# Pooling mixer, two feed-forward blocks and three-branch attention over paged caches

A Trainium2 kernel in raw Bass, and a series of changes to it. Each change is traced through the code, then its result is given.

The kernel takes 256 prompt tokens and 64 sample tokens through a windowed pooling mixer, a feed-forward block, key, value and query projections, compressed, selected and window attention, and a second feed-forward block. Each engine has its own hand-written instruction stream, and named semaphores carry every order between streams and loads. The sync queue streams weight panels and cache pages into SBUF, the scalar, vector and Pool engines split operands into high and low parts, and the tensor engine accumulates products in eight PSUM banks. Many SBUF buffers are views at fixed offsets in shared regions such as `X`, `Z` and `HID`, so a load into one view has to wait until the earlier views of those bytes are finished. Cache compression multiplies the rows of 16 pages, `rowsK` and then `rowsV`, by the weights `w1K` and `w1V`.

## The inputs

The reference program's inputs, by name, type and shape:

~~~text
x_prompt: float32 [1, 256, 2048]
x_sample: float32 [8, 8, 2048]
state_pool: float32 [1, 8, 15, 2048]
cache_cmp_kv: float32 [20, 128, 2, 4, 128]
cache_slc_kv: float32 [20, 128, 2, 4, 128]
state_win_kv: float32 [8, 256, 2, 4, 128]
page_table: int32 [8, 2]
norms: float32 [2, 4, 2048]
w_pool: float32 [1, 4, 512, 512]
pool_scale: float32 [1, 2048]
kv_norm: float32 [2048]
w_kv: float32 [2048, 3072]
cmp_pos: float32 [2, 32, 128]
cmp_w1: float32 [2, 32, 128, 128]
cmp_b1: float32 [2, 128]
cmp_w2: float32 [2, 128, 128]
w_q: float32 [1, 2048, 2096]
w_o: float32 [1, 2048, 2048]
rel_bias: float32 [32, 16]
w_ffn_in: float32 [2, 2048, 11264]
w_ffn_out: float32 [2, 5632, 2048]
~~~

## The kernel

This version passes the check below. Parts that the changes do not touch are left out, as marked.

~~~python
from contextlib import ExitStack
import numpy as np
import concourse.bass as bass
from concourse import mybir
F32 = mybir.dt.float32
F32R = mybir.dt.float32r
I32 = mybir.dt.int32
ALU = mybir.AluOpType
ACT = mybir.ActivationFunctionType
AX = mybir.AxisListType
P = 128
D = 2048
KT = D // P
SEQ, DB, DS = 256, 8, 8
NS = DB * DS
NT = SEQ + NS
PAST = 256
PAGE = 128
NPG = PAST // PAGE
DFF = 5632
HT = DFF // P
NQ = 4
HQ = HT // NQ
BUF = 15
EXT_P = BUF + SEQ
EXT_B = BUF + DS
EXT = EXT_P + DB * EXT_B
NG = 4
GC = KT // NG
NH, NKV, HD = 16, 4, 128
GQ = NH // NKV
NBR = 3
NBUCK = 32
CB, CS = 32, 16
NCMP = (PAST - CB) // CS + 1
NSUB = PAST // CS
NROW = (NKV - 1) * (NT // CS) + NSUB
EPS = 1e-6
SCALE = HD ** -0.5
NEG = -1e30
NEW = NS
PW = KT * P
PO = HQ * P
P_POOL, P_FFN0 = 0, NG
PER_Q = 2 * HQ + KT
P_KV = P_FFN0 + NQ * PER_Q
N_KVT = NBR * 2 * NKV
P_Q = P_KV + N_KVT
N_QT = NH + 1
P_WO = P_Q + N_QT
P_FFN1 = P_WO + KT
TOFF = KT - NG
C_ID, C_IM, C_HS, C_INV, C_RV = 0, 128, 192, 192 + 3 * 128, 192 + 3 * 128 + NG * NT
C_N = C_RV + 1
G_POOL, G_KV = 8, 9
NE = SEQ + PAST + DS - 1
NL = PAST + SEQ - P + DS
def plan_sbuf(nc):
# ... lines 59 to 64 left out
    used = {}
    def at(name, where, shape, dt=F32, off=None):
        n = int(np.prod(shape[1:])) * 4
        start = used.get(where, 0) if off is None else off
        used[where] = start + (n + 31) // 32 * 32
        return nc.alloc_sbuf_tensor_at(name, list(shape), dt, offset=region[where] + start)
    at.used = used
    return at
SW_S = PAST + NEW
SPANS_P = ((0, NCMP), (16, P), (144, P), (272, NCMP), (288, SEQ), (544, SEQ))
NC4 = NKV * NCMP
SPANS_S = ((0, NC4), (64, SW_S), (64 + SW_S, SW_S))
def rep(ap, n):
    return ap.unsqueeze(1).broadcast_to([ap.shape[0], n, ap.shape[1]])
def spread(ap, n):
    return ap.unsqueeze(2).broadcast_to([ap.shape[0], ap.shape[1], n])
def pick(ap, off, step, n, w):
    return ap[:, off:off + n * step].rearrange("p (n s) -> p n s", n=n)[:, :, 0:w]
def build(nc, x, st, gains, consts, onehot, rel, w_pool, w_in0, w_in1, w_out0, w_out1, w_kv, w_q, w_o, flips,
          cmp_data, cmp_w1, cmp_pos, cmp_b1, cmp_w2, slc_k, slc_kv, win_k, win_kv, pages,
          y_out, pool_p_out, pool_s_out, kv_out, win_out):
    at = plan_sbuf(nc)
# ... lines 87 to 101 left out
    NP_ALL = DB * NPG
    rowsK = (at("rowsK0", "LO", [P, NP_ALL // 2, CS, 32], off=0), at("rowsK1", "RAW", [P, NP_ALL // 2, CS, 32], off=0))
    w1K = at("w1K", "Y", [P, CB, P], off=0)
    sq_all = at("sq_all", "X", [P, 4, GC * NT], off=0)
    hg_front = at("hg_front", "HI", [P, 3 * GC, NT], off=0)
    hg_back = at("hg_back", "X", [P, GC, NT], off=(KT + GC) * NT * 4)
    w_rawX = at("w_rawX", "X", [P, PW], off=KT // 2 * NT * 4)
    rowsV = at("rowsV", "HID", [P, NP_ALL, CS, 32], off=0)
    stS = at("stS", "X", [P, KT, DB, BUF], off=2 * KT * NT * 4 - KT * DB * BUF * 4)
    w1V = at("w1V", "Z", [P, CB, P], off=0)
    sub1 = at("sub1", "Z", [P, DB * NKV, NSUB])
    brow = at("brow", "Z", [P, P])
    winA = at("winA", "Z", [P, GC, EXT], off=0)
    winB = at("winB", "Z", [P, GC, EXT])
    inv = at("inv", "Z", [P, NG, CS])
    w1Kp = at("w1Kp", "RAW", [P, CB, P], off=0)
    w1Vp = at("w1Vp", "Z", [P, CB, P], off=0)
# ... lines 119 to 124 left out
    SW = 832
    sc = at("sc", "Z", [P, 3, SW], off=0)
    pT = at("pT", "Z", [P, 2, 1024])
    biasSC = at("biasSC", "Z", [P, NC4], off=CB * P * 4 + 2080)
    cst = at("cst", "S", [P, C_INV])
    few = at("few", "S", [P, 8])
    rv, epsc, epsr, b1, b1e = few[:, 0:1], few[:, 1:2], few[:, 2:3], few[:, 3:5], few[:, 5:7]
# ... lines 132 to 144 left out
    trow = at("trow", "Z", [NH, NE], off=CB * P * 4)
    pos = at("pos", "S", [P, 2, CB])
    w2 = at("w2", "S", [P, 2, P])
    hcS = at("hcS", "S", [P, 2, DB * NKV * NCMP])
# ... lines 149 to 161 left out
    neg = at("neg", "S", [P, 3, 6])
    tot = at("tot", "S", [P, 3, 6])
    rec = at("rec", "S", [P, 3, 6])
    pgs = at("pgs", "S", [1, NP_ALL], I32)
    ident = cst[:, C_ID:C_ID + P]
    row_dram = nc.dram_tensor("bias_by_distance", (NH, NL), F32, kind="Internal").ap()
    bias_dram = nc.dram_tensor("bias_rows", (NH, P, NL), F32, kind="Internal").ap()
    ps = nc.alloc_psum_tensor("ps", [P, 8, 512], F32)
    STAT = 7
    def group_banks(c):
        return 1 - c % 2, 2, 3, 4
    def r_post(c):
        return ps[:, c % 2, 0:NT]
    sem = nc.alloc_semaphore
    x_in, const_in, st_in = [sem("x_in%d" % n) for n in range(4)], sem("const_in"), sem("st_in")
    cmp_half = sem("cmp_half")
    inv_in, w1K_in, sqx_made, x_sum = sem("inv_in"), [sem("w1K_in0"), sem("w1K_in1")], sem("sqx_made"), sem("x_sum")
    gain_in, pos_in = sem("gain_in"), sem("pos_in")
    pages_in, cmpK_in = sem("pages_in"), [sem("cmpK_in0"), sem("cmpK_in1")]
    w1V_in, cmpV_in = sem("w1V_in"), [sem("cmpV_in0"), sem("cmpV_in1")]
    raw_in = [sem("raw_in0"), sem("raw_in1")]
    w1Vp_in, w1Kp_in, oh_in, trow_out = sem("w1Vp_in"), sem("w1Kp_in"), sem("oh_in"), sem("trow_out")
    row_out = sem("row_out")
    bias_in, bias_s_in = sem("bias_in"), sem("bias_s_in")
    pastK_in, pastV_in = sem("pastK_in"), sem("pastV_in")
    states_out, rows_out, win_stored, y_stored = sem("states_out"), sem("rows_out"), sem("win_stored"), sem("y_stored")
    hi_made, lo_made, tile_made = sem("hi_made"), sem("lo_made"), sem("tile_made")
    bank_read = [sem("bank_read0"), sem("bank_read1")]
    hid_hi_made, hid_made, y_zero = sem("hid_hi_made"), sem("hid_made"), sem("y_zero")
    set_made, acc_made = sem("set_made"), sem("acc_made")
    sq_made, stat_made, root_made, r_made = (sem(n) for n in ("sq_made", "stat_made",
                                                                       "root_made", "r_made"))
    yn_made, h_made, hacc_made, hg_made = sem("yn_made"), sem("h_made"), sem("hacc_made"), sem("hg_made")
    y_pool, y_dve = sem("y_pool"), sem("y_dve")
    xhi_made, x_made, x_used = sem("xhi_made"), sem("x_made"), sem("x_used")
    silu_made, sgr_made = sem("silu_made"), sem("sgr_made")
    st_set, ext_made, ext_saved = sem("st_set"), sem("ext_made"), sem("ext_saved")
    mix_made, mixhi_made, mix_ready = sem("mix_made"), sem("mixhi_made"), sem("mix_ready")
    cmp_sum, cmp_pre, cmp_hid, kc_sum, kc_made = (sem(n) for n in ("cmp_sum", "cmp_pre", "cmp_hid", "kc_sum",
                                                                   "kc_made"))
# ... lines 202 to 218 left out
    UNITS = NH + DB
    BY_POOL = [i for i in range(KT) if i % 2 == 0 or i in (3, 7)]
    sub1p = sub0[:, 8:8 + NKV, :]
    def by_tokens(t, g):
        t = t[:, g * GC:(g + 1) * GC, :] if t.shape[1] == KT else t
        return t[:, :, 0:SEQ], t[:, :, SEQ:NT].rearrange("p c (b j) -> p c b j", b=DB)
    def by_positions(t, g):
        t = t[:, g * GC:(g + 1) * GC, :] if t.shape[1] == KT else t
        return t[:, :, BUF:EXT_P], t[:, :, EXT_P:EXT].rearrange("p c (b j) -> p c b j", b=DB)[:, :, :, BUF:EXT_B]
    def bias_at(u):
        return (u + NH // 2) % NH
    def unit(p):
        b, k = divmod(p, 3)
        return NH + b if k == 1 else 2 * b + k // 2
    def place(u):
        return 3 * (u - NH) + 1 if u >= NH else 3 * (u // 2) + 2 * (u % 2)
    def is_sample(p):
        return 0 <= p < UNITS and unit(p) >= NH
    ext_s = ext[:, :, EXT_P:EXT].rearrange("p c (b j) -> p c b j", b=DB)
    def tiles_before(c, half):
        if isinstance(half, int):
            n = c + 2 * half
            return n * GC if n <= NG else n + TOFF
        return half * 2 + (c + TOFF)
    @block.sync
    def _(sp):
# ... lines 245 to 255 left out
        def across(c, src, s):
            slot = (c + s) % 2
            sp.wait_ge(lo_made, c + s - 1)
            sp.dma_start(w_raw[:, slot, :].rearrange("p (n w) -> p n w", n=GC),
                         src[0:GC, :, s * GC * P:(s + 1) * GC * P].rearrange("n p w -> p n w")).then_inc(raw_in[slot], 16)
        def ffn(c, w_in, w_out, first=0):
            def outs(q19, q16):
                with sp.Fori(0, KT // 2) as i:
                    for j in range(2):
                        panel(c + 2 * HQ + j, q19 + i, w_out[q16 + i * 2 + j], PO)
            for s in range(first, GC):
                across(c, w_in, s)
            with sp.Fori(2, HQ) as i:
                for j in range(2):
                    panel(c + j, i, w_in[i * 2 + j], PW)
            outs(0, 0)
            with sp.Fori(1, NQ) as q:
                with sp.Fori(0, HQ) as i:
                    for j in range(2):
                        panel(c + j, q * (PER_Q // 2) + i, w_in[q * (2 * HQ) + i * 2 + j], PW)
                outs(q * (PER_Q // 2), q * KT)
        def page(p):
            return sp.value_load(pgs[0:1, p:p + 1], min_val=0, max_val=cmp_data.shape[1] - 1)
        sp.dma_start(pgs[:, :], pages[:, :]).then_inc(pages_in, 16)
        for i in range(4):
            sp.dma_start(h[:, i * GC:(i + 1) * GC, :], x[:, i * GC:(i + 1) * GC, :]).then_inc(x_in[i], 16)
        sp.dma_start(pos[:, :, :], cmp_pos[:, :, :]).then_inc(pos_in, 16)
        sp.dma_start(w1K[:, 0:CS, :], cmp_w1[0, :, 0:CS, :]).then_inc(w1K_in[0], 16)
        sp.wait_ge(pages_in, 16)
        half = NP_ALL // 2
        for p in range(half):
            if p == half // 2:
                sp.dma_start(stS[:, :, :, :], st[:, :, :, :]).then_inc(st_in, 16)
            sp.dma_start(rowsK[0][:, p, :, :], cmp_data[0, page(p)]).then_inc(cmpK_in[0], 16)
        sp.dma_start(w1K[:, CS:CB, :], cmp_w1[0, :, CS:CB, :]).then_inc(w1K_in[1], 16)
        sp.dma_start(inv[:, :, :], consts[:, C_INV:C_RV].rearrange("p (g t) -> p g t", g=NG)[:, :, 0:CS]).then_inc(inv_in, 16)
        for p in range(half):
            sp.dma_start(rowsK[1][:, p, :, :], cmp_data[0, page(half + p)]).then_inc(cmpK_in[1], 16)
        sp.wait_ge(stat_made, 1)
        sp.dma_start(w_rawX[:, :], w_pool[0]).then_inc(raw_in[0], 16)
        sp.dma_start(cst[:, :], consts[:, 0:C_INV]).then_inc(const_in, 16)
        sp.dma_start(rv[:, :], consts[:, C_RV:C_RV + 1], allow_slow_non_contiguous=True).then_inc(const_in, 16)
        sp.dma_start(b1[:, :], cmp_b1[:, :]).then_inc(const_in, 16)
        sp.dma_start(w2[:, :, :], cmp_w2[:, :, :]).then_inc(const_in, 16)
        sp.dma_start(tab[0:NBUCK, :], rel[:, :]).then_inc(const_in, 16)
        sp.wait_ge(lo_made, 1)
        sp.dma_start(w_rawX[:, :], w_pool[1]).then_inc(raw_in[1], 16)
        sp.wait_ge(cmp_sum, 1)
        panel(2, 0, w_pool[2], PW)
        panel(3, 0, w_pool[3], PW)
        sp.wait_ge(mix_made, NG)
        sp.dma_start(w1V[:, :, :], cmp_w1[1]).then_inc(w1V_in, 16)
        sp.wait_ge(mix_ready, NG)
        sp.wait_ge(states_out, 32)
        for p in range(NP_ALL):
            if p == half:
                across(P_FFN0, w_in0, 0)
                across(P_FFN0, w_in0, 1)
            if p < half and p % 2:
                continue
            sp.dma_start(rowsV[:, p, :, :], cmp_data[1, page(p)]).then_inc(cmpV_in[p // half], 16)
        ffn(P_FFN0, w_in0, w_out0, 2)
        for s in range(GC):
            across(P_KV, w_kv, s)
        with sp.Fori(2, N_KVT // 2) as i:
            for j in range(2):
                panel(P_KV + j, i, w_kv[i * 2 + j], PW)
        section(P_Q, N_QT, w_q, PW)
        sp.wait_ge(trow_sum, 1)
        sp.dma_start(w1Vp[:, :, :], cmp_w1[1]).then_inc(w1Vp_in, 16)
        sp.wait_ge(bank_read[(P_Q - 1) % 2], (P_Q - 1 + TOFF) // 2 + 1)
        sp.wait_ge(bank_read[P_Q % 2], (P_Q - 2 + TOFF) // 2 + 1)
        t = bias_dram.tensor
        sp.wait_ge(trow_out, 16 * (NH // 2))
        sp.dma_start(bias_s[:, :], bass.AP(t, DS - 1, [[P * NL, NH], [NL - 1, DS], [1, PAST + DS]])).then_inc(bias_s_in, 16)
        def bias_half(n):
            h0 = n * (NH // 2)
            sp.dma_start(biasP[:, bias_at(h0):bias_at(h0) + NH // 2, :],
# ... lines 334 to 340 left out
        def load_keys(b):
            if b:
                sp.wait_ge(s_made, place(NH + b - 1) + 1)
            for p in range(NPG):
                sp.dma_start(pastK[:, 0, :, p * PAGE:(p + 1) * PAGE], slc_k[page(b * NPG + p)]).then_inc(pastK_in, 16)
            sp.dma_start(pastK[:, 1, :, :], win_k[b]).then_inc(pastK_in, 16)
        def load_values(b):
            if b:
                sp.wait_ge(o_made, place(NH + b - 1) + 1)
            for p in range(NPG):
                sp.dma_start(pastV[:, 0, p, :], slc_kv[page(b * NPG + p), :, 1, :]).then_inc(pastV_in, 16)
            sp.dma_start(pastV[:, 1, :, :], win_kv[b, :, 1, :].rearrange("(t p) n -> p t n", p=P)).then_inc(pastV_in, 16)
        load_keys(0)
# ... lines 354 to 369 left out
        for i in range(0, KT, 2):
# ... lines 371 to 373 left out
            sp.dma_start(y_out[:, i:i + 2, :], h[:, i:i + 2, :]).then_inc(y_stored, 16)
        sp.wait_ge(states_out, 32)
        sp.wait_ge(rows_out, 16 * DB)
        sp.wait_ge(win_stored, 16 * DB)
        sp.wait_ge(y_stored, 16 * KT // 2)
    @block.scalar
    def _(act):
        A = nc.scalar.activation
        def hi_split(c, half, width=PW, src=None):
            slot = c % 2
            src = w_raw[:, slot, 0:width] if src is None else src
            act.wait_ge(raw_in[slot], half * 16 + 16 * (c // 2 + 1))
            if not isinstance(half, int) or c + 2 * half >= 2:
                act.wait_ge(tile_made, tiles_before(c - 1, half))
            nc.scalar.copy(w_hi[:, slot, 0:width], src).then_inc(hi_made, 1)
        def tile_wait(c, half):
            act.wait_ge(tile_made, half * 2 + (c + TOFF + 1))
# ... lines 391 to 397 left out
        def sqrt_table():
            A(epsr[:, :], epsc[:, :], ACT.Sqrt)
        def rms_root(m):
            act.wait_ge(stat_made, m + 1)
            A(root[:, :], ps[:, STAT, 0:NT], ACT.Sqrt, bias=epsc[:, 0:1], scale=1.0 / D).then_inc(root_made, 1)
        def x_high(k, g, i):
            A(x_hi[:, i, :], h[:, i, :], ACT.Copy, scale=gn[:, g, i:i + 1]).then_inc(xhi_made, 1)
# ... lines 405 to 410 left out
        def gelu(n, c, dst):
            act.wait_ge(cmp_pre, n + 1)
            act.wait_ge(b1_made, c + 1)
            A(dst.rearrange("p (a s) -> p a s", s=NCMP), sub0[:, 0:dst.shape[1] // NCMP, 0:NCMP],
              ACT.Gelu_apprx_tanh, bias=b1e[:, c:c + 1]).then_inc(cmp_hid, 1)
        def ffn(c, m, next_width, free=lambda: None, after=lambda: None):
            def gate(half, i):
                act.wait_ge(bank_read[c % 2], half + ((c + TOFF) // 2 + 1))
                A(sg[:, :], sg[:, :], ACT.Silu).then_inc(silu_made, 1)
            def up(half, i):
                act.wait_ge(bank_read[(c + 1) % 2], half + ((c + 1 + TOFF) // 2 + 1))
                nc.scalar.copy(hid_hi[:, i, :], hb[:, :]).then_inc(hid_hi_made, 1)
            def pair(q19, i, w):
                half = q19 + i
                gate(half, i)
                hi_split(c + 2, half, w)
                up(half, i)
                hi_split(c + 3, half, w)
            def out_steps(q19, w_last):
                with act.Fori(0, KT // 2 - 1) as i:
                    for j in range(2):
                        hi_split(c + 2 * HQ + 2 + j, q19 + i, PO)
                if w_last:
                    for j in range(2):
                        hi_split(c + 2 * HQ + KT + j, q19, w_last)
            free()
            gate(0, 0)
            up(0, 0)
            hi_split(c + 6, 0)
            gate(1, 1)
            up(1, 1)
            gate(2, 2)
            up(2, 2)
            hi_split(c + 7, 0)
            after()
            with act.Fori(3, HQ - 1) as i:
                pair(0, i, PW)
            pair(0, HQ - 1, PO)
            out_steps(0, PW)
            with act.Fori(1, NQ - 1) as q:
                with act.Fori(0, HQ - 1) as i:
                    pair(q * (PER_Q // 2), i, PW)
                pair(q * (PER_Q // 2), HQ - 1, PO)
                out_steps(q * (PER_Q // 2), PW)
            q19 = (NQ - 1) * (PER_Q // 2)
            with act.Fori(0, HQ - 1) as i:
                pair(q19, i, PW)
            pair(q19, HQ - 1, PO)
            o = c + 2 * HQ + 2 * q19
            def next_split(i):
                if i < KT - 2:
                    hi_split(o + i + 2, 0, PO)
                elif next_width and i == KT - 2:
                    hi_split(o + i + 2, 0, next_width)
            sqrt_table()
            squares(m, y, lambda i: act.wait_ge(bank_read[(o + i) % 2], (o + i + TOFF) // 2 + 1), next_split)
        def post_and_pre(a, m, k, g, c):
            rms_root(m)
            hi_split(c + 1, 0)
            for i in range(KT):
                act.wait_ge(h_made, KT * a + i + 1)
                x_high(k, g, i)
                A(y[:, i, :], h[:, i, :], ACT.Copy, scale=gn[:, g, i:i + 1]).then_inc(hg_made, 1)
                if i == 9:
                    hi_split(c + 2, 0)
                if i == 13:
                    hi_split(c + 3, 0)
            squares_pre(a, 0, 8)
            hi_split(c + 4, 0)
            squares_pre(a, 8, KT)
            hi_split(c + 5, 0)
            rms_root(m + 1)
        act.dma_start(gn[:, :, :], gains[:, :, :]).then_inc(gain_in, 16)
        act.wait_ge(set_made, 1)
        sqrt_table()
        def hg(i):
            return hg_front[:, i, :] if i < 3 * GC else hg_back[:, i - 3 * GC, :]
        def gained(lo, hi):
            for i in range(lo, hi):
                A(hg(i), h[:, i, :], ACT.Copy, scale=gn[:, 0, i:i + 1]).then_inc(hgx_made, 1)
        def histories(lo, hi):
            nc.scalar.copy(ext_s[:, lo:hi, :, 0:BUF], stS[:, lo:hi, :, :]).then_inc(st_set, 1)
        for q in range(4):
            act.wait_ge(x_in[q], 16)
            nc.scalar.square(sq_all[:, q, :], h[:, q * GC:(q + 1) * GC, :].rearrange("p c t -> p (c t)")).then_inc(sqx_made, 1)
        act.wait_ge(gain_in, 16)
        gained(0, 2 * GC)
        rms_root(0)
        gained(2 * GC, 3 * GC)
        act.wait_ge(st_in, 16)
        histories(0, GC)
        def save_states(g):
            c = slice(g * GC, (g + 1) * GC)
            act.wait_ge(ext_made, (1, 2, 4, 3)[g])
            nc.scalar.copy(stP[:, c, :], ext[:, c, SEQ:EXT_P])
            nc.scalar.copy(stS[:, c, :, :], ext_s[:, c, :, DS:EXT_B]).then_inc(ext_saved, 1)
        def mix_high(g):
            act.wait_ge(mix_made, g + 1)
            for dst, src in zip(by_tokens(x_hi, g), by_positions(ext, g)):
                last = nc.scalar.copy(dst, src)
            last.then_inc(mixhi_made, 1)
        def pool_tile(n):
            act.wait_ge(tile_made, n + 1)
            A(y[:, n, :], ps[:, n % 2, 0:NT], ACT.Copy, scale=gn[:, G_POOL, n:n + 1]).then_inc(bank_read[n % 2], 1)
        def square_y(i):
            act.wait_ge(bank_read[i % 2], i // 2 + 1)
            if i >= 2:
                act.wait_ge(acc_made, i)
            nc.scalar.square(sq[:, i % 2, :], y[:, i, :]).then_inc(sq_made, 1)
# ... lines 520 to 528 left out
        save_states(3)
        save_states(2)
        hi_split(1, 0, src=w_rawX[:, :])
        pool_tile(0)
        act.wait_ge(lo_made, 2)
        mix_high(2)
        for n in range(1, GC):
            pool_tile(n)
        hi_split(2, 0)
        for n in range(GC):
            pool_tile(GC + n)
            square_y(n)
        hi_split(3, 0)
        pool_tile(2 * GC)
        mix_high(3)
        for n in range(1, GC):
            pool_tile(2 * GC + n)
            square_y(GC + n - 1)
        act.wait_ge(pages_in, 16)
        act.wait_ge(mix_ready, NG)
        act.wait_ge(states_out, 32)
        for p in range(1, NP_ALL // 2, 2):
            at_page = act.value_load(pgs[0:1, p:p + 1], min_val=0, max_val=cmp_data.shape[1] - 1)
            act.dma_start(rowsV[:, p, :, :], cmp_data[1, at_page]).then_inc(cmpV_in[0], 16)
        for i in range(2 * GC - 1, KT):
            square_y(i)
        hi_split(P_FFN0, 0)
        gelu(0, 0, hcS[:, 0, :])
        sqrt_table()
        post_and_pre(0, 1, 0, 2, P_FFN0)
        ffn(P_FFN0, 3, PW, after=lambda: gelu(1, 1, hcS[:, 1, :]))
        post_and_pre(1, 3, 1, G_KV, P_KV)
        hi_split(P_KV + 6, 0)
        hi_split(P_KV + 7, 0)
        with act.Fori(3, N_KVT // 2 - 1) as i:
            for j in range(2):
                hi_split(P_KV + 2 + j, i)
        hi_split(P_Q, 0)
        for i in range(KT):
            if i < KT - 1:
                act.wait_ge(x_used, i + 1)
            else:
# ... lines 571 to 579 left out
        def copy_vP(n):
            act.wait_ge(vt_sum, n + 1)
            nc.scalar.copy(vP[:, n // 2, n % 2, :], ps[:, 4 + n, :]).then_inc(vt_made, 1)
# ... lines 583 to 604 left out
        def out_high(p):
# ... lines 606 to 609 left out
            else:
                o = SEQ + (u - NH) * DS
                act.wait_ge(oN_sum, u - NH + 1)
                nc.scalar.copy(x_hi[:, :, o:o + DS], ps[:, bank, P:2 * P].rearrange("p (h i) -> p h i", h=NH)).then_inc(ohi_made, 1)
        def page(p):
            return act.value_load(pgs[0:1, p:p + 1], min_val=0, max_val=slc_kv.shape[0] - 1)
        def out_rows(p):
            act.wait_ge(o_made, p + 1)
            nc.scalar.copy(oN[:, :], ps[:, 6 + p % 2, 0:P]).then_inc(oN_made, 1)
            b = unit(p) - NH + 1
            if b < DB:
                act.wait_ge(o_made, place(NH + b - 1) + 1)
                for n in range(NPG):
                    act.dma_start(pastV[:, 0, n, :], slc_kv[page(b * NPG + n), :, 1, :]).then_inc(pastV_in, 16)
                act.dma_start(pastV[:, 1, :, :], win_kv[b, :, 1, :].rearrange("(t p) n -> p t n", p=P)).then_inc(pastV_in, 16)
        for s in range(UNITS + 4):
# ... lines 626 to 649 left out
    def _(dve):
        V = nc.vector
# ... lines 652 to 662 left out
        def tile_wait(c, half):
            dve.wait_ge(tile_made, half * 2 + (c + TOFF + 1))
# ... lines 665 to 674 left out
            def t_add(i):
                return ps[:, STAT - i % 2 * lag, 0:NT]
# ... lines 677 to 705 left out
        def last_norm(a, m, g):
# ... lines 707 to 713 left out
            for i in range(KT):
                j = mine.index(i) % 2 if i in mine else 0
                dst = t_add[j] if i in mine else y[:, i, :]
                if i in mine and mine.index(i) >= 2:
                    dve.wait_ge(y_dve, mine.index(i) - 1)
                V.scalar_tensor_tensor(out=dst, in0=y[:, i, :], scalar=gn[:, g, i:i + 1], in1=r_post(0),
# ... lines 720 to 724 left out
        V.memset(tab[NBUCK:NBUCK + 1, :], NEG).then_inc(tab_made, 1)
        dve.wait_ge(sqx_made, 2)
        link(V.tensor_tensor(sq_all[:, 0, :], sq_all[:, 0, :], sq_all[:, 1, :], ALU.add))
        dve.wait_ge(sqx_made, 3)
        link(V.tensor_tensor(sq_all[:, 0, :], sq_all[:, 0, :], sq_all[:, 2, :], ALU.add))
        dve.wait_ge(sqx_made, 4)
        link(V.tensor_tensor(sq_all[:, 1, :], sq_all[:, 0, :], sq_all[:, 3, :], ALU.add))
        link(V.tensor_tensor(sq_all[:, 3, 0:2 * NT], sq_all[:, 1, 0:2 * NT], sq_all[:, 1, 2 * NT:4 * NT], ALU.add))
# ... lines 733 to 743 left out
        def mix_low(g):
            if g == 2:
                dve.wait_ge(states_out, 32)
            dve.wait_ge(mixhi_made, g + 1)
            for dst, high, src in zip(by_tokens(x_lo, g), by_tokens(x_hi, g), by_positions(ext, g)):
                last = V.tensor_tensor(dst, src, high.bitcast(F32), ALU.subtract)
            last.then_inc(mix_ready, 1)
        def blocks(t):
            return t[:, :, 0:EXT_P], t[:, :, EXT_P:EXT].rearrange("p c (b j) -> p c b j", b=DB)
        def window_sums(g, between=lambda n: None):
            w = 2 ** (g + 1)
            src, bufs = ext[:, g * GC:(g + 1) * GC, :], (winA, winB)
            if g == 0:
                dve.wait_ge(inv_in, 16)
            else:
                dve.wait_ge(mix_made, g)
# ... lines 760 to 769 left out
            first = total[:, :, 0:w - 1]
            V.scalar_tensor_tensor(out=first, in0=first, scalar=float(w), in1=rep(inv[:, g, 0:w - 1], GC),
                                   op0=ALU.mult, op1=ALU.mult)
            full = rep(inv[:, g, CS - 1:CS].broadcast_to([P, DB * DS]), GC).rearrange("p c (b j) -> p c b j", b=DB)
            link(V.tensor_tensor(total_s, total_s, full, ALU.mult))
            dve.wait_ge(ext_saved, (1, 2, 4, 4)[g])
            V.scalar_tensor_tensor(out=x_, in0=total, scalar=1.0 / w, in1=x_, op0=ALU.mult, op1=ALU.subtract)
            V.tensor_tensor(x_s, total_s, x_s, ALU.subtract).then_inc(mix_made, 1)
        def cmp_join(n, bank, nseq, pages_apart):
# ... lines 779 to 787 left out
            else:
                V.tensor_copy(sub0[:, 0:nseq, :], pick(ps[:, bank, :], 0, NT // CS, NKV, NSUB))
                last = V.tensor_copy(sub1p[:, 0:nseq, :], pick(ps[:, bank, :], P, NT // CS, NKV, NSUB))
            link(last)
            s1 = sub1 if pages_apart else sub1p
            V.tensor_tensor(sub0[:, 0:nseq, 0:NCMP], sub0[:, 0:nseq, 0:NCMP], s1[:, 0:nseq, 1:NSUB],
                            ALU.add).then_inc(cmp_pre, 1)
        def bias_rows(c, bank):
            dve.wait_ge(brow_sum, c + 1)
            V.tensor_copy(brow[:, :], ps[:, bank, 0:P]).then_inc(brow_made, 1)
# ... lines 798 to 838 left out
        def ffn(c, next_width, after=lambda: None):
            def pair(q19, i, w, banks=(c % 2, (c + 1) % 2), first=True, second=True):
                half = q19 + i
                n = pairs_before(c, q19, i)
                tile_wait(c, half)
                V.tensor_tensor(sg[:, :], ps[:, banks[0], 0:NT], r[:, :], ALU.mult).then_inc(bank_read[c % 2], 1)
                if first:
                    lo_split(c + 2, half, w)
                dve.wait_ge(silu_made, n)
                V.tensor_tensor(sg[:, :], sg[:, :], r[:, :], ALU.mult).then_inc(sgr_made, 1)
                tile_wait(c + 1, half)
                dve.wait_ge(sgr_made, n)
                dve.wait_ge(hid_made, n)
                V.tensor_tensor(hb[:, :], sg[:, :], ps[:, banks[1], 0:NT], ALU.mult).then_inc(bank_read[(c + 1) % 2], 1)
                if second:
                    lo_split(c + 3, half, w)
                else:
                    dve.wait_ge(bank_read[(c + 1) % 2], half + ((c + 1 + TOFF) // 2 + 1))
            def pairs_before(c_, q19, i):
                base = 1 if c_ == P_FFN0 else 1 + HT
                if isinstance(q19, int):
                    return i + (base + (q19 // (PER_Q // 2)) * HQ)
                return i + q_reg[0] * HQ + base
            def outs(q19, w_last, n_last=2):
                o = c + 2 * HQ
                def one(j, i, n):
                    tile_wait(o + j, q19 + i)
                    V.tensor_tensor(y[:, n, :], y[:, n, :], ps[:, (o + j) % 2, 0:NT], ALU.add).then_inc(bank_read[(o + j) % 2], 1)
                with dve.Fori(0, KT // 2 - 1) as i:
                    for j in range(2):
                        one(j, i, i * 2 + j)
                        lo_split(o + 2 + j, q19 + i, PO)
                for j in range(2):
                    one(j, KT // 2 - 1, KT - 2 + j)
                    if w_last and j < n_last:
                        lo_split(o + 2 + j, q19 + (KT // 2 - 1), w_last)
            q_reg = [0]
            dve.wait_ge(y_zero, 1 if c == P_FFN0 else 2)
            tile_wait(c + 3, 0)
            pair(0, 0, PW, group_banks(c)[0:2], False, False)
            lo_split(c + 6, 0)
            pair(0, 1, PW, group_banks(c)[2:4], False, False)
            pair(0, 2, PW, first=False)
            after()
            with dve.Fori(3, HQ - 1) as i:
                pair(0, i, PW)
            pair(0, HQ - 1, PO)
            outs(0, PW)
            with dve.Fori(1, NQ - 1) as q:
                q_reg[0] = q
                with dve.Fori(0, HQ - 1) as i:
                    pair(q * (PER_Q // 2), i, PW)
                pair(q * (PER_Q // 2), HQ - 1, PO)
                outs(q * (PER_Q // 2), PW)
            q19 = (NQ - 1) * (PER_Q // 2)
            with dve.Fori(0, HQ - 1) as i:
                pair(q19, i, PW)
            pair(q19, HQ - 1, PO)
            outs(q19, next_width, 1)
# ... lines 898 to 950 left out
        n0 = len(range(P + CB - 1, SEQ, CS))
        V.tensor_copy(biasC[:, 0, :, 0:n0], biasP[:, :, P + CB - 1:SEQ:CS]).then_inc(bias_made, 1)
        dve.wait_ge(bias_made, 1)
        crow_copy(1, 0)
# ... lines 955 to 976 left out
        def scores_s(p):
            b, s3, a = unit(p) - NH, p % 3, 2 * (p % 2)
            W = PAST + NEW
# ... lines 980 to 1053 left out
    def _(pool):
        G = nc.gpsimd
# ... lines 1056 to 1070 left out
        def ffn(m):
            base = a_pairs[0]
            def pair(i, before):
                pool.wait_ge(hid_hi_made, i + before + 1)
                G.tensor_tensor(hid_lo[:, i, :], hb[:, :], hid_hi[:, i, :].bitcast(F32),
                                ALU.subtract).then_inc(hid_made, 1)
            with pool.Fori(0, NQ) as q:
                with pool.Fori(0, HQ) as i:
                    pair(i, q * HQ + base)
                b = q + (0 if m == 3 else NQ)
                pool.dma_start(win_out[b], win_kv[b, DS:PAST].rearrange("t c n -> t (c n)")).then_inc(win_stored, 16)
            a_pairs[0] += HT
            if m == 3:
                pool.wait_ge(cmp_pre, 2)
                pool.dma_start(oh[:, :], onehot[:, :]).then_inc(oh_in, 16)
            add_squares(m)
# ... lines 1087 to 1089 left out
        G.memset(ext[:, :, 0:BUF], 0.0).then_inc(set_made, 1)
        pool.wait_ge(ext_saved, NG)
        pool.dma_start(pool_p_out[:, :, :], stP[:, :, :]).then_inc(states_out, 16)
        pool.dma_start(pool_s_out[:, :, :, :], stS[:, :, :, :]).then_inc(states_out, 16)
        add_squares(1)
        x_lows(0, 0)
# ... lines 1096 to 1116 left out
        for p in range(UNITS):
# ... lines 1118 to 1127 left out
            else:
                W = PAST + NEW
# ... lines 1130 to 1142 left out
    def _(pe):
        M = nc.tensor.matmul
        T = nc.tensor.transpose
        def tile(c, half, kt, xh, xl, ready=None, used=None):
# ... lines 1147 to 1153 left out
            for k in range(kt):
# ... lines 1155 to 1159 left out
                last = M(out, wl, xh[:, k, :], start=False, stop=(k == kt - 1))
                if used and k < kt - 1:
                    last.then_inc(used, 1)
            last.then_inc(tile_made, 1)
        def stay_warm(n):
            for _ in range(n):
                M(ps[:, 5, 0:P], ones[:, :], ones[:, :], start=True, stop=True)
# ... lines 1167 to 1173 left out
                    def at_tile(w, n):
                        return w[:, slot, (n * GC + kk) * P:(n * GC + kk + 1) * P]
# ... lines 1176 to 1185 left out
            def sums(k):
                if k == 4:
                    pre_sum(m)
# ... lines 1189 to 1200 left out
        def x_ready(k):
            return lambda i: pe.wait_ge(x_made, 16 * k + i + 1)
        def ffn(c, k, m, hid_before):
            def quarter(q19, hid_need):
                def hidden(k):
                    if k == 0:
                        pe.wait_ge(hid_made, hid_need)
                    if k == HQ - 1:
                        pe.wait_ge(hid_made, hid_need + 1)
                with pe.Fori(0, KT // 2) as i:
                    for j in range(2):
                        tile(c + 2 * HQ + j, q19 + i, HQ, hid_hi, hid_lo, None if j else hidden)
            group(c, k)
            after_group(c, m)
            with pe.Fori(3, HQ) as i:
                for j in range(2):
                    tile(c + j, i, KT, x_hi, x_lo)
            quarter(0, hid_before + HQ)
            with pe.Fori(1, NQ) as q:
                with pe.Fori(0, HQ) as i:
                    for j in range(2):
                        tile(c + j, q * (PER_Q // 2) + i, KT, x_hi, x_lo)
                quarter(q * (PER_Q // 2), q * HQ + (hid_before + HQ))
        def compress(bank, w1, rows, half, j):
            w = NP_ALL * 16
            return M(ps[:, bank + j // CS, half * w:(half + 1) * w], w1[:, j, :], rows[:, :, j % CS, :],
                     start=(j % CS == 0), stop=(j % CS == CS - 1))
        def pos_bias(bank, c, w1):
            for j in range(CB):
                q = slice(32 * (j % 4), 32 * (j % 4) + 32)
                last = M(ps[q, bank, 0:P], pos[:, c, j:j + 1].broadcast_to([P, 32]), w1[:, j, :],
                         start=(j < 4), stop=(j >= CB - 4))
            last.then_inc(brow_sum, 1)
        def turn_bias(bank, c):
            pe.wait_ge(brow_made, c + 1)
            M(ps[:, bank, P:P + 1], brow[:, :], ones[:, 0:1], start=True, stop=True).then_inc(b1_sum, 1)
        pe.wait_ge(set_made, 1)
        pe.wait_ge(x_sum, 1)
        M(ps[:, STAT, 0:NT], ones[:, :], acc[:, :], start=True, stop=True).then_inc(stat_made, 1)
        pe.wait_ge(w1K_in[0], 16)
        pe.wait_ge(cmpK_in[0], 16 * (NP_ALL // 2))
        for j in range(CS):
            compress(2, w1K, rowsK[0], 0, j)
        pe.wait_ge(w1K_in[1], 16)
        for j in range(CS, CB):
            last = compress(2, w1K, rowsK[0], 0, j)
        last.then_inc(cmp_half, 1)
        pe.wait_ge(pos_in, 16)
        pos_bias(4, 0, w1K)
        pe.wait_ge(cmpK_in[1], 16 * (NP_ALL // 2))
        for j in range(CB):
            last = compress(2, w1K, rowsK[1], 1, j)
        last.then_inc(cmp_sum, 1)
        turn_bias(4, 0)
        for g in range(NG):
            pe.wait_ge(lo_made, g + 1)
            pe.wait_ge(mix_ready, g + 1)
            for n in range(GC):
                t = g * GC + n
                if t >= 2:
                    pe.wait_ge(bank_read[t % 2], t // 2)
                for k in range(GC):
                    o = (n * GC + k) * P
                    wh, wl = w_hi[:, g % 2, o:o + P], w_lo[:, g % 2, o:o + P]
                    M(ps[:, t % 2, 0:NT], wh, x_hi[:, g * GC + k, :], start=(k == 0), stop=False)
                    M(ps[:, t % 2, 0:NT], wh, x_lo[:, g * GC + k, :], start=False, stop=False)
                    last = M(ps[:, t % 2, 0:NT], wl, x_hi[:, g * GC + k, :], start=False, stop=(k == GC - 1))
                last.then_inc(tile_made, 1)
# ... lines 1269 to 1271 left out
        def values(half, lo, hi):
            n = NP_ALL // 2
            pe.wait_ge(cmpV_in[half], 16 * n)
            for j in range(lo, hi):
                last = compress(5, w1V, rowsV[:, half * n:(half + 1) * n, :, :], half, j)
            return last
        values(0, 0, 20)
# ... lines 1279 to 1285 left out
        acc_sum(3)
        stay_warm(18)
        group(P_KV, 1)
        after_group(P_KV, 4)
# ... lines 1290 to 1304 left out
        def crow_part(c, w1, lo, hi):
            halves = w1[:, :, :].rearrange("p (a j) f -> p a j f", a=2)
            for j in range(lo, hi):
                rows = kvT[:, c * NKV:(c + 1) * NKV, :].rearrange("p h t -> p (h t)")[:, j:j + NROW * CS - CS + 1:CS]
                last = M(ps[0:NROW, 2 + c, 0:2 * P], rows, halves[:, :, j, :], start=(j == 0), stop=(j == CS - 1))
            return last
        def turn_sums(n, c):
# ... lines 1312 to 1322 left out
        pe.wait_ge(w1Vp_in, 16)
        crow_part(1, w1Vp, 0, CS).then_inc(crow_sum, 1)
        pe.wait_ge(w1Kp_in, 16)
        crow_part(0, w1Kp, 0, 6)
# ... lines 1327 to 1333 left out
        last.then_inc(g_sum, 1)
        crow_part(0, w1Kp, 6, CS).then_inc(crow_sum, 1)
        turn_values(0)
        turn_values(1)
# ... lines 1338 to 1357 left out
        def kT(br, v):
            return kvT[:, (br + 1) * 2 * NKV + v, :]
# ... lines 1360 to 1376 left out
            def stacked(v):
                return qS[:, b, v * GQ:(v + 1) * GQ, :].rearrange("p h i -> p (h i)"), slice(32 * v, 32 * v + 32)
# ... lines 1379 to 1390 left out
        def transposes(p):
# ... lines 1392 to 1404 left out
            W = PAST + NEW
# ... lines 1406 to 1412 left out
        def outputs(p):
# ... lines 1414 to 1419 left out
            if u < NH:
                v = slice((u // GQ) * HD, (u // GQ + 1) * HD)
                O = ps[:, bank, 0:SEQ]
# ... lines 1423 to 1430 left out
            def head(n):
                return slice(n * HD, (n + 1) * HD), ps[32 * n:32 * n + 32, bank, 0:HD]
            for br in range(2):
                for k in range(2):
                    for n in range(NKV):
                        v, O = head(n)
                        c0 = (br * 2 + k) * P + 32 * n
                        M(O, t[:, c0:c0 + 32], pastV[:, br, k, v], start=(br == 0 and k == 0), stop=False)
            for n in range(NKV):
                v, O = head(n)
# ... lines 1441 to 1465 left out
        acc_sum(5)
        stay_warm(18)
        ffn(P_FFN1, 3, 6, HT)
        acc_sum(7)
    block_ctx.close()
_IN_NAMES = ("x", "st", "gains", "consts", "onehot", "rel", "w_pool", "w_in0", "w_in1", "w_out0", "w_out1", "w_kv", "w_q",
             "w_o", "flips", "cmp_data", "cmp_w1", "cmp_pos", "cmp_b1", "cmp_w2", "slc_k", "slc_kv", "win_k", "win_kv", "pages")
_OUTS = (("y_out", (P, KT, NT)), ("pool_p_out", (P, KT, BUF)), ("pool_s_out", (P, KT, DB, BUF)),
         ("kv_out", (P, N_KVT, NT)), ("win_out", (DB, PAST - DS, 2 * NKV * HD)))
# ... lines 1475 to 1479 left out
def shape_constants():
# ... lines 1481 to 1484 left out
    for br in range(NBR):
        c[:3 * NH, C_HS + br * P:C_HS + (br + 1) * P] = np.arange(3 * NH)[:, None] == br * NH + np.arange(P)[None, :] // DS
    for g in range(NG):
        w = 2 ** (g + 1)
        c[:, C_INV + g * NT:C_INV + g * NT + SEQ] = np.float32(1) / np.minimum(w, np.arange(SEQ) + 1).astype(np.float32)
        c[:, C_INV + g * NT + SEQ:C_INV + (g + 1) * NT] = np.float32(1) / w
    c[:, C_RV] = np.arange(P) >= CB - 1
    hot = np.zeros((NBUCK + 1, NE), np.float32)
    d = PAST + DS - 1 - np.arange(NE)
# ... lines 1494 to 1498 left out
def kernel(**inputs):
# ... lines 1500 to 1502 left out
    def chunks(m):
        t = m.reshape(-1, KT, P).transpose(2, 1, 0)
        return t.reshape(P, KT, *m.shape[:-1])
    def panels(w, kt):
        k, n = w.shape
        return w.reshape(kt, P, n // P, P).transpose(2, 1, 0, 3).reshape(n // P, P, kt * P)
    def ffn_in(w):
        gate, up = panels(w[:, :DFF], KT), panels(w[:, DFF:], KT)
        return np.stack([gate, up], 1).reshape(2 * HT, P, PW)
    def ffn_out(w):
        return np.concatenate([panels(w[q * HQ * P:(q + 1) * HQ * P], HQ) for q in range(NQ)])
    consts, hot, flip = shape_constants()
    x_all = np.concatenate([a["x_prompt"].reshape(SEQ, D), a["x_sample"].reshape(NS, D)])
    norms = a["norms"].reshape(8, D)
    gains = np.concatenate([norms, a["pool_scale"].reshape(1, D), a["kv_norm"].reshape(1, D)])
    w_q = a["w_q"][0]
    w_q = np.concatenate([w_q, np.zeros((D, N_QT * P - w_q.shape[1]), w_q.dtype)], 1)
    cmp_rows = a["cache_cmp_kv"]
    n_pages = cmp_rows.shape[0]
    arrays = {
        "x": chunks(x_all),
        "st": chunks(a["state_pool"][0].reshape(DB * BUF, D)).reshape(P, KT, DB, BUF),
        "gains": gains.reshape(10, KT, P).transpose(2, 0, 1),
        "consts": consts, "onehot": hot, "flips": flip, "rel": a["rel_bias"],
        "w_pool": a["w_pool"][0].reshape(NG, GC, P, GC, P).transpose(0, 2, 3, 1, 4).reshape(NG, P, PW),
        "w_in0": ffn_in(a["w_ffn_in"][0]), "w_in1": ffn_in(a["w_ffn_in"][1]),
        "w_out0": ffn_out(a["w_ffn_out"][0]), "w_out1": ffn_out(a["w_ffn_out"][1]),
# ... lines 1530 to 1542 left out
    for name in _IN_NAMES:
        v = np.ascontiguousarray(arrays[name])
        sent[name + "_dram"] = v
        args.append(nc.dram_tensor(name + "_dram", v.shape, mybir.dt.from_np(v.dtype), kind="ExternalInput").ap())
    for name, shape in _OUTS:
        args.append(nc.dram_tensor(name + "_dram", shape, F32, kind="ExternalOutput").ap())
# ... lines 1549 to 1559 left out
~~~

## The check

Each version is built for the chip and then run in the instruction-level simulator with its race detector on. The run must end, and the outputs must be finite and agree with the reference within bounds. A version can fail by a data race (a PSUM bank conflict among them), a semaphore race, a deadlock, NaN or inf, wrong values, a read of memory that it has not written, or a refusal by the build. The simulator fills memory that was never written with NaN and refuses most reads of bytes that still belong to an earlier tile.

## Change 1, to the kernel above

~~~diff
--- before.py
+++ after.py
@@ -311,8 +311,6 @@
             if p == half:
                 across(P_FFN0, w_in0, 0)
                 across(P_FFN0, w_in0, 1)
-            if p < half and p % 2:
-                continue
             sp.dma_start(rowsV[:, p, :, :], cmp_data[1, page(p)]).then_inc(cmpV_in[p // half], 16)
         ffn(P_FFN0, w_in0, w_out0, 2)
         for s in range(GC):
@@ -544,12 +542,6 @@
         for n in range(1, GC):
             pool_tile(2 * GC + n)
             square_y(GC + n - 1)
-        act.wait_ge(pages_in, 16)
-        act.wait_ge(mix_ready, NG)
-        act.wait_ge(states_out, 32)
-        for p in range(1, NP_ALL // 2, 2):
-            at_page = act.value_load(pgs[0:1, p:p + 1], min_val=0, max_val=cmp_data.shape[1] - 1)
-            act.dma_start(rowsV[:, p, :, :], cmp_data[1, at_page]).then_inc(cmpV_in[0], 16)
         for i in range(2 * GC - 1, KT):
             square_y(i)
         hi_split(P_FFN0, 0)
~~~

The first eight pages of `rowsV` are now all loaded from the sync queue, and the scalar queue no longer loads the odd-numbered ones. Two things are to be checked: whether the waits on `mix_ready` and `states_out` before the sync loop cover every earlier use of the bytes under `rowsV`, and whether `cmpV_in[0]` still reaches the count that `values(0, ...)` waits for.

`rowsV` is 16 pages of 16 × 32 × 4 = 2048 bytes per partition at offset 0 of `HID`. The sync queue passes `sp.wait_ge(mix_ready, NG)` and `sp.wait_ge(states_out, 32)` before its first page. `mix_low` raises `mix_ready` after reading `ext`, behind `mixhi_made`, which `mix_high` raises behind `mix_made`, the last step of `window_sums`. `states_out` gets 16 from each of two stores on the Pool queue, issued after `pool.wait_ge(ext_saved, NG)`. Behind both thresholds the reads of `ext` and the two state stores are finished. The removed scalar loads waited for the same two values, so the odd pages are written behind the same signals as the even pages beside them. The page numbers in `pgs` are covered by `sp.wait_ge(pages_in, 16)`. The scalar work after the removed waits keeps its own, such as those on `bank_read` and `acc_made` in `square_y` and on `raw_in` and `tile_made` in `hi_split`.

With `half` = 8, pages 0 to 7 all increment `cmpV_in[0]`: 8 × 16 = 128. `values(0, 0, 20)` waits for `16 * n` with `n` = 8, also 128, the full count of those eight loads. In this loop the `across` calls come only at `p == half`, so no first-half page stands behind their waits on `lo_made`. All eight pages have landed when `compress` reads them.

Verdict: it passes the check.

Result: the version passed the check.

## Change 2, to the kernel above

~~~diff
--- before.py
+++ after.py
@@ -177,7 +177,7 @@
     cmp_half = sem("cmp_half")
     inv_in, w1K_in, sqx_made, x_sum = sem("inv_in"), [sem("w1K_in0"), sem("w1K_in1")], sem("sqx_made"), sem("x_sum")
     gain_in, pos_in = sem("gain_in"), sem("pos_in")
-    pages_in, cmpK_in = sem("pages_in"), [sem("cmpK_in0"), sem("cmpK_in1")]
+    pages_in, cmpK_in = sem("pages_in"), [sem("cmpK_in0"), sem("cmpK_in1"), sem("cmpK_in2")]
     w1V_in, cmpV_in = sem("w1V_in"), [sem("cmpV_in0"), sem("cmpV_in1")]
     raw_in = [sem("raw_in0"), sem("raw_in1")]
     w1Vp_in, w1Kp_in, oh_in, trow_out = sem("w1Vp_in"), sem("w1Kp_in"), sem("oh_in"), sem("trow_out")
@@ -1238,9 +1238,12 @@
         pe.wait_ge(x_sum, 1)
         M(ps[:, STAT, 0:NT], ones[:, :], acc[:, :], start=True, stop=True).then_inc(stat_made, 1)
         pe.wait_ge(w1K_in[0], 16)
-        pe.wait_ge(cmpK_in[0], 16 * (NP_ALL // 2))
-        for j in range(CS):
-            compress(2, w1K, rowsK[0], 0, j)
+        w, n = NP_ALL * 8, NP_ALL // 4
+        for q in range(2):
+            pe.wait_ge(cmpK_in[q], 16 * n)
+            for j in range(CS):
+                M(ps[:, 2, q * w:(q + 1) * w], w1K[:, j, :], rowsK[0][:, q * n:(q + 1) * n, j, :],
+                  start=(j == 0), stop=(j == CS - 1))
         pe.wait_ge(w1K_in[1], 16)
         for j in range(CS, CB):
             last = compress(2, w1K, rowsK[0], 0, j)
~~~

The first `CS` compression matmuls over `rowsK[0]` are split into two groups of four pages, each behind its own wait on `cmpK_in[q]`, and a third semaphore is allocated. Two things are to be checked: whether the `start=True` of the second group leaves the first group's sums in bank 2 intact, and whether `cmpK_in[q]` at `16 * n` means that group's pages have landed.

`w` is 16 × 8 = 128 and `n` is 4, so group 0 writes columns 0 to 127 of bank 2 and group 1 columns 128 to 255. Group 0 has issued all `CS` matmuls before group 1's `start=True`. On the Trainium skill's page "PSUM — Partial Sum Buffer", that flag clears the bank's written bits and leaves the data. Nothing in the rest of the key compression adds to columns 0 to 127: `compress` with `j` from `CS` goes to bank 3, and `rowsK[1]` uses columns 256 to 511. The sums stay intact.

The sync queue still puts all eight loads of `rowsK[0]` on `cmpK_in[0]`, with no wait between them, for a total of 8 × 16 = 128. The first new wait asks for 64. The skill's page "DMA: Bandwidth & Descriptors" says a load's 16 engines finish independently and that increments of a later load can fill the count. Parts of pages 4 to 7 can make up 64 while a piece of pages 0 to 3 is still missing.

A second fault follows at `q` = 1: `cmpK_in[1]` counts `rowsK[1]`, not pages 4 to 7. The `q` = 0 wait comes earlier in the tensor queue, so its ambiguous count is met first.

Verdict: it fails with a semaphore race.

Result: the version failed with a semaphore race.

~~~text
SemaphoreRace: PE (I-5805) waits for semaphore $115 cmpK_in0 >= 64, which can be met by SP (I-146) (incremented it to 16), SP (I-160) (incremented it to 32), SP (I-174) (incremented it to 48), SP (I-188) (incremented it to 64) and also by SP (I-203) (incremented it to 80), SP (I-217) (incremented it to 96), SP (I-231) (incremented it to 112), SP (I-245) (incremented it to 128): on hardware the wait may pass after either.
~~~

## Change 3, to the kernel above

~~~diff
--- before.py
+++ after.py
@@ -177,7 +177,7 @@
     cmp_half = sem("cmp_half")
     inv_in, w1K_in, sqx_made, x_sum = sem("inv_in"), [sem("w1K_in0"), sem("w1K_in1")], sem("sqx_made"), sem("x_sum")
     gain_in, pos_in = sem("gain_in"), sem("pos_in")
-    pages_in, cmpK_in = sem("pages_in"), [sem("cmpK_in0"), sem("cmpK_in1")]
+    pages_in, cmpK_in = sem("pages_in"), [sem("cmpK_in0"), sem("cmpK_in1"), sem("cmpK_in2")]
     w1V_in, cmpV_in = sem("w1V_in"), [sem("cmpV_in0"), sem("cmpV_in1")]
     raw_in = [sem("raw_in0"), sem("raw_in1")]
     w1Vp_in, w1Kp_in, oh_in, trow_out = sem("w1Vp_in"), sem("w1Kp_in"), sem("oh_in"), sem("trow_out")
@@ -279,18 +279,14 @@
         sp.dma_start(pgs[:, :], pages[:, :]).then_inc(pages_in, 16)
         for i in range(4):
             sp.dma_start(h[:, i * GC:(i + 1) * GC, :], x[:, i * GC:(i + 1) * GC, :]).then_inc(x_in[i], 16)
-        sp.dma_start(pos[:, :, :], cmp_pos[:, :, :]).then_inc(pos_in, 16)
         sp.dma_start(w1K[:, 0:CS, :], cmp_w1[0, :, 0:CS, :]).then_inc(w1K_in[0], 16)
         sp.wait_ge(pages_in, 16)
         half = NP_ALL // 2
         for p in range(half):
-            if p == half // 2:
-                sp.dma_start(stS[:, :, :, :], st[:, :, :, :]).then_inc(st_in, 16)
-            sp.dma_start(rowsK[0][:, p, :, :], cmp_data[0, page(p)]).then_inc(cmpK_in[0], 16)
+            sp.dma_start(rowsK[0][:, p, :, :], cmp_data[0, page(p)]).then_inc(cmpK_in[p // (half // 2)], 16)
         sp.dma_start(w1K[:, CS:CB, :], cmp_w1[0, :, CS:CB, :]).then_inc(w1K_in[1], 16)
-        sp.dma_start(inv[:, :, :], consts[:, C_INV:C_RV].rearrange("p (g t) -> p g t", g=NG)[:, :, 0:CS]).then_inc(inv_in, 16)
         for p in range(half):
-            sp.dma_start(rowsK[1][:, p, :, :], cmp_data[0, page(half + p)]).then_inc(cmpK_in[1], 16)
+            sp.dma_start(rowsK[1][:, p, :, :], cmp_data[0, page(half + p)]).then_inc(cmpK_in[2], 16)
         sp.wait_ge(stat_made, 1)
         sp.dma_start(w_rawX[:, :], w_pool[0]).then_inc(raw_in[0], 16)
         sp.dma_start(cst[:, :], consts[:, 0:C_INV]).then_inc(const_in, 16)
@@ -481,6 +477,8 @@
             hi_split(c + 5, 0)
             rms_root(m + 1)
         act.dma_start(gn[:, :, :], gains[:, :, :]).then_inc(gain_in, 16)
+        act.dma_start(inv[:, :, :], consts[:, C_INV:C_RV].rearrange("p (g t) -> p g t", g=NG)[:, :, 0:CS]).then_inc(inv_in, 16)
+        act.dma_start(pos[:, :, :], cmp_pos[:, :, :]).then_inc(pos_in, 16)
         act.wait_ge(set_made, 1)
         sqrt_table()
         def hg(i):
@@ -493,6 +491,8 @@
         for q in range(4):
             act.wait_ge(x_in[q], 16)
             nc.scalar.square(sq_all[:, q, :], h[:, q * GC:(q + 1) * GC, :].rearrange("p c t -> p (c t)")).then_inc(sqx_made, 1)
+            if q == 1:
+                act.dma_start(stS[:, :, :, :], st[:, :, :, :]).then_inc(st_in, 16)
         act.wait_ge(gain_in, 16)
         gained(0, 2 * GC)
         rms_root(0)
@@ -1235,19 +1235,24 @@
             pe.wait_ge(brow_made, c + 1)
             M(ps[:, bank, P:P + 1], brow[:, :], ones[:, 0:1], start=True, stop=True).then_inc(b1_sum, 1)
         pe.wait_ge(set_made, 1)
+        pe.wait_ge(sqx_made, 4)
+        stay_warm(6)
         pe.wait_ge(x_sum, 1)
         M(ps[:, STAT, 0:NT], ones[:, :], acc[:, :], start=True, stop=True).then_inc(stat_made, 1)
         pe.wait_ge(w1K_in[0], 16)
-        pe.wait_ge(cmpK_in[0], 16 * (NP_ALL // 2))
-        for j in range(CS):
-            compress(2, w1K, rowsK[0], 0, j)
+        w, n = NP_ALL * 8, NP_ALL // 4
+        for q in range(2):
+            pe.wait_ge(cmpK_in[q], 16 * n)
+            for j in range(CS):
+                M(ps[:, 2, q * w:(q + 1) * w], w1K[:, j, :], rowsK[0][:, q * n:(q + 1) * n, j, :],
+                  start=(j == 0), stop=(j == CS - 1))
         pe.wait_ge(w1K_in[1], 16)
         for j in range(CS, CB):
             last = compress(2, w1K, rowsK[0], 0, j)
         last.then_inc(cmp_half, 1)
         pe.wait_ge(pos_in, 16)
         pos_bias(4, 0, w1K)
-        pe.wait_ge(cmpK_in[1], 16 * (NP_ALL // 2))
+        pe.wait_ge(cmpK_in[2], 16 * (NP_ALL // 2))
         for j in range(CB):
             last = compress(2, w1K, rowsK[1], 1, j)
         last.then_inc(cmp_sum, 1)
~~~

The `pos`, `inv` and `stS` loads move to the scalar queue, the `rowsK[0]` loads and matmuls are split over two semaphores, and `stay_warm(6)` precedes the statistics matmul. Two things are to be checked: whether each `cmpK_in` wait equals the full count of the loads it guards, and whether `ones` and bank 5 are ready for `stay_warm` at that point.

`half // 2` is 4, so `cmpK_in[p // (half // 2)]` counts pages 0 to 3 on index 0 and pages 4 to 7 on index 1, 4 × 16 = 64 each. The waits ask for `16 * n` with `n` = 4, also 64. `rowsK[1]` puts 8 × 16 = 128 on `cmpK_in[2]`, and its wait asks for 128. Each wait takes its semaphore's whole count, which means landed data. `pos_in`, `inv_in` and `st_in` each keep one load of 16. In the printed sync lines these three loads stood behind no wait on compute, only `stS` and `inv` behind `pages_in`, so issuing them from another queue crosses no earlier user of their bytes. `stS` starts at byte 33280 of `X`, beyond `sq_all`, which ends at 20480, and `hg_back`, which ends at 30720.

`stay_warm` reads only `ones` and writes columns 0 to 127 of bank 5. `pe.wait_ge(set_made, 1)` opens the tensor queue; the write of `ones` is among the lines left out, but the statistics matmul there reads `ones` and `acc`, and `acc` is the one behind `x_sum`, which leaves `set_made` for `ones`. `sqx_made` reaches 4 from four scalar squares that depend on `x_in` and `set_made`, not on the tensor queue. The next printed use of bank 5 is `compress(5, ...)` on the same queue, whose `j` = 0 matmul has `start=True` and overwrites, so nothing reads the warming products.

Verdict: it passes the check.

Result: the version passed the check.
